# A change to a kernel

A Trainium2 kernel in raw Bass. Each change is traced through the code before it is run; then its result is given, and at the end why.

## The inputs

From the reference program:

~~~python
D_MODEL = 1024
BATCH = 1
SEQ = 128
DEPTH = 2
DEC_BATCH = 1
DEC_SEQ = 512
PAST_LEN = 128
GRID_W = 64
H_A = 4
DK_A = 128
DV_A = 128
CONV_K = 3
CHUNK = 64
H_B = 4
DQK_B = 64
DV_B = 2 * DQK_B
H_C = 8
NOPE_C = 128
ROPE_C = 64
V_C = 128
Q_LORA = 384
KV_LORA = 256
D_FF = 2816
N_EXPERTS = 8
TOP_K = 2
D_FF_EXPERT = 1408
ROPE_BASE = 10000.0
Q_BLOCK = 128
EPS = 1e-6
EVEN_IN_SIZES = (H_A * DK_A, H_A * DK_A, H_A * DV_A, H_A * DV_A, H_A, H_A, H_A, H_A,
                 H_B * 2 * DQK_B, H_B * 2 * DQK_B, H_B * DV_B)
EVEN_IN = sum(EVEN_IN_SIZES)
ODD_IN = Q_LORA + KV_LORA + ROPE_C
kernel_name = 'hybrid_deltanet_diffattn_mla_dit_step'
f32 = jnp.float32
~~~

The reference program's inputs, by name, type and shape:

~~~text
x_prompt: float32 [1, 128, 1024]
x_sample: float32 [1, 512, 1024]
state_delta: float32 [1, 1, 2, 4, 128, 128]
cache_diff_k: float32 [1, 1, 4, 128, 128]
cache_diff_v: float32 [1, 1, 4, 128, 128]
cache_mla_ckv: float32 [1, 1, 128, 256]
cache_mla_krope: float32 [1, 1, 128, 64]
c: float32 [1, 1024]
c_ctx: float32 [1024]
mod_w: float32 [2, 1024, 6144]
mod_b: float32 [2, 6144]
norm_mix: float32 [2, 1024]
norm_ffn: float32 [2, 1024]
final_norm: float32 [1024]
ev_w_in: float32 [1, 1024, 3600]
ev_conv_w: float32 [1, 3, 1536]
ev_a_log: float32 [1, 2, 4]
ev_dt_bias: float32 [1, 2, 4]
ev_onorm: float32 [1, 128]
ev_lambda: float32 [1, 4, 64]
ev_subln: float32 [1, 128]
ev_w_out: float32 [1, 1024, 1024]
ffn_w_gu: float32 [1, 1024, 5632]
ffn_w_down: float32 [1, 2816, 1024]
od_w_in: float32 [1, 1024, 704]
od_q_norm: float32 [1, 384]
od_kv_norm: float32 [1, 256]
od_w_uq: float32 [1, 384, 1536]
od_w_ukv: float32 [1, 256, 2048]
od_w_out: float32 [1, 1024, 1024]
moe_router: float32 [1, 1024, 8]
moe_w_gu: float32 [1, 8, 1024, 2816]
moe_w_down: float32 [1, 8, 1408, 1024]
~~~

## The kernel

This version passes the check below. Parts that the changes do not touch are left out, as marked.

~~~python
from contextlib import ExitStack
import numpy as np
import concourse.bass as bass
from concourse import mybir
ALU = mybir.AluOpType
ACT = mybir.ActivationFunctionType
AX = mybir.AxisListType
F32 = mybir.dt.float32
U32 = mybir.dt.uint32
I32 = mybir.dt.int32
F32R = mybir.dt.float32r
P = 128
D = 1024
KD = D // P
MODS = 2 * 6 * D // 256
MOD_FIRST = 2 * D // 256
SEQ, DEC_SEQ, PAST = 128, 512, 128
T = SEQ + DEC_SEQ
NT = T // P
HT = T // 2
TK = T + PAST
SEGS = ((0, SEQ, 0), (SEQ, T, 1))
H = 4
HC = 8
ROPE = 64
FC = 2816 // P
NE = 8
EC = 1408 // P
WS = 5
WB = 2048
# ... lines 31 to 34 left out
IT = 2 * P
ITEMS = (2 * T + NE * (IT - 1)) // IT
LK = 11
C_ID, C_ONE, C_TRI, C_NEG, C_LVL, C_ROT = 0, 128, 256, 512, 768, 768 + LEVELS * 256
C_IOTA = C_ROT + 128
C_EPS = C_IOTA + IT
# ... lines 41 to 44 left out
S_NORM, S_MODB, S_CONV = 0, 40, 136
S_ONORM, S_SUBLN, S_QN, S_KVN, S_DTB, S_ALOG, S_C = 172, 173, 174, 177, 179, 187, 195
S_COLS = S_C + 16
class Ring:
    def __init__(self, slots):
        self.slots, self.used, self.stages = slots, [0] * slots, {}
    def plan(self, stage, each, turns=1):
        per = [(each - s + self.slots - 1) // self.slots for s in range(self.slots)]
        self.stages[stage] = (list(self.used), per, each, turns)
        self.used = [u + turns * p for u, p in zip(self.used, per)]
    def use(self, stage, j, turn=0):
        before, per, _, _ = self.stages[stage]
        s = j % self.slots
        return s, turn * per[s] + before[s] + j // self.slots
class Steps:
    def __init__(self, eng, sem):
        self.eng, self.sem, self.n, self.off = eng, sem, 0, 0
    def did(self, ins):
        ins.then_inc(self.sem, 1)
        self.n += 1
    def sync(self):
        self.eng.wait_ge(self.sem, self.n + self.off)
    def then(self, ins):
        self.did(ins)
        self.sync()
    def loop(self, turn, each):
        self.start, self.off = self.n, turn * each
    def end(self, each, turns):
        assert self.n - self.start == each, (self.n - self.start, each)
        self.n, self.off = self.start + each * turns, 0
def spread(ap, axis, n):
    v = ap.unsqueeze(axis)
    shape = list(v.shape)
    shape[axis] = n
    return v.broadcast_to(shape)
def attention_items(heads):
    return [(h, t) for h in range(heads) for t in range(NT)]
def attention_plan(heads, streams):
    items = attention_items(heads)
    plan = []
# ... lines 85 to 92 left out
def program(nc, I, O):
    with ExitStack() as ctx:
        def sb(name, shape, dt=F32):
            return ctx.enter_context(nc.sbuf_tensor(name, shape, dt))
        def sem(name):
            return ctx.enter_context(nc.semaphore(name))
        with ExitStack() as plain:
            cst = plain.enter_context(nc.sbuf_tensor("cst", [P, CST], F32))
            wring = plain.enter_context(nc.sbuf_tensor("wring", [P, WS, WB], F32))
            hT = plain.enter_context(nc.sbuf_tensor("hT", [P, KD, T], F32))
            tmp = plain.enter_context(nc.sbuf_tensor("tmp", [P, KD * T], F32))
            arena = plain.enter_context(nc.sbuf_tensor("arena", [P, 25600], F32))
        cst_x = sb("cst_x", [P, CST], F32R)
        wring_x = sb("wring_x", [P, WS, WB], F32R)
        hT_x, tmp_x = sb("hT_x", [P, KD * T], F32R), sb("tmp_x", [P, KD * T], F32R)
        arena_x = sb("arena_x", [P, 25600 - 1024], F32R)
        wslot = [wring[:, s, :] for s in range(WS)] + [cst[:, C_NEG:C_ROT]]
        wslot_x = [wring_x[:, s, :] for s in range(WS)] + [cst_x[:, C_NEG:C_ROT]]
# ... lines 111 to 113 left out
        wsm = sb("wsm", [P, S_COLS])
# ... lines 115 to 119 left out
        modcol = sb("modcol", [P, 12 * 16])
        modA = sb("modA", [P, 4, KD, 2])
        rstd = sb("rstd", [P, T])
# ... lines 123 to 134 stand in the diff
        ident, ones = cst[:, C_ID:C_ID + P], cst[:, C_ONE:C_ONE + P]
        tri = [cst[:, C_TRI + d * P:C_TRI + (d + 1) * P] for d in range(2)]
        rot = cst[:, C_ROT:C_ROT + P]
        iota = cst[:, C_IOTA:C_IOTA + IT]
        eps = cst[:, C_EPS:C_EPS + 1]
        cos, sin = cossin[:, 0, :], cossin[:, 1, :]
        def chunks(base, n, width):
            return arena[:, base:base + n * width].rearrange("p (n w) -> p n w", n=n)
        def exact(base, *shape):
            names = "abc"[:len(shape)]
            return arena_x[:, base:base + int(np.prod(shape))].rearrange(
                f"p ({' '.join(names)}) -> p {' '.join(names)}", **dict(zip(names, shape)))
        xc = xT[:, :].rearrange("p (k t) -> p k t", k=KD)
# ... lines 148 to 157 left out
        Sst = [hT[:, :, :].rearrange("p k t -> p (k t)")[:, i * 1024:(i + 1) * 1024] for i in range(2)]
        crow = rstd[:, 0:KD * 32]
        mrow = hT[:, 3, P:T]
# ... lines 161 to 171 stand in the diff
        dhi = exact((FC + 2) * T, 4, LK * P)
        sg = arena[:, FC * T:(FC + 2) * T].rearrange("p (b t) -> p b t", b=2)
        fhi = exact((FC + 2) * T, 3, WB)
# ... lines 175 to 181 left out
        w_full = [sem(f"w_full{s}") for s in range(WS + 1)]
        ps_full = [sem(f"ps_full{s}") for s in range(4)]
        ps_free = [sem(f"ps_free{s}") for s in range(4)]
# ... lines 185 to 191 stand in the diff
            sem(n) for n in ("csilu_ready", "crow_ready", "lam_ready", "modA_ready"))
        sq_ready, hs_ready, h_ready = (sem(n) for n in ("sq_ready", "hs_ready", "h_ready"))
        conv_ready, qkv_ready, cn_sq, cn_out = (sem(n) for n in ("conv_ready", "qkv_ready", "cn_sq", "cn_out"))
        gate_in, gate_e, gate_l, g_ready = (sem(n) for n in ("gate_in", "gate_e", "gate_l", "g_ready"))
        decay_in, decay_out = sem("decay_in"), sem("decay_out")
        mx_ready, a_ready = sem("mx_ready"), sem("a_ready")
        gb_ready, e_in, e_out, c_ready, dt_ready = (
            sem(n) for n in ("gb_ready", "e_in", "e_out", "c_ready", "dt_ready"))
        s_zero, r_ready, vd_ready = sem("s_zero"), sem("r_ready"), sem("vd_ready")
        os_ready, od_ready, on_ready = sem("os_ready"), sem("od_ready"), sem("on_ready")
# ... lines 202 to 207 stand in the diff
        ahi_ready = sem("ahi_ready")
        whi_ready, wlo_ready, wlo_pool_ready = sem("whi_ready"), sem("wlo_ready"), sem("wlo_pool_ready")
        kv_out, state_out, mla_out, y_out = (sem(n) for n in ("kv_out", "state_out", "mla_out", "y_out"))
        astep = Steps(nc.scalar, act_step)
        R = Ring(4)
# ... lines 213 to 216 left out
        for lv in range(1, LEVELS):
            TRI += [("T1", lv, 0), ("T1", lv, 1), ("mA", lv + 1)]
            for d in range(2):
# ... lines 220 to 228 stand in the diff
                ("cum", 1, 1), ("tri", DL * NT, 1), ("scan", 5 * NT, 1), ("onrm", NT, 1), ("eo", 4, 2),
                ("norm1", 1, 1), ("fgu", 2 * EC, 2), ("fdn", 2, 4),
                ("norm2", 1, 1), ("oi", 7, 1), ("mlan", 2, 1), ("uqn", HC, 1), ("uqr", 8, 1), ("kn", HC, 1),
                ("vv", NT + 1, 1), ("att1", len(plan_c), 1), ("oo", 4, 2),
                ("norm3", 1, 1), ("rt", 1, 1), ("ht", NT, 1), ("cnt", 1, 1), ("moe0", 4, 1),
# ... lines 234 to 240 stand in the diff
            return *R.use(stage, j, turn), ps_full, ps_free
        def filled(last, stage, j, turn=0):
            s, _, written, _ = slot_use(stage, j, turn)
            last.then_inc(written[s], 1)
        def freed(last, stage, j, turn=0):
            s, _, _, free = slot_use(stage, j, turn)
            last.then_inc(free[s], 1)
        def take(stage, j, turn=0):
            s, n, _, free = slot_use(stage, j, turn)
            if not (isinstance(n, int) and n == 0):
                nc.tensor.wait_ge(free[s], n)
            return s
        def full(eng, stage, j, turn=0):
            s, n, written, _ = slot_use(stage, j, turn)
            eng.wait_ge(written[s], n + 1)
            return s
        def done(eng, stage, j, turn=0):
            s, n, _, free = slot_use(stage, j, turn)
            eng.wait_ge(free[s], n + 1)
        W = Ring(WS)
        loads = {
# ... lines 262 to 273 left out
            "uqn": (I["w_uq"][0:2], 1536, 2, 1, lambda j: ("uqn", 4 * j + 3)),
            "uqr": (I["w_uq"][2:3], 1536, 1, 1, lambda j: ("uqr", uq_order.index(("P", 3)))),
            "kn": (I["w_ukv"][0:1], WB, 1, 1, lambda j: ("kn", HC - 1)),
# ... lines 277 to 283 stand in the diff
            if stage == "moe":
                W.slots, W.used = WS + 1, W.used + [0]
            W.plan(stage, each, turns)
# ... lines 287 to 291 left out
        def wuse(stage, j, turn=0):
            before, per, _, _ = W.stages[stage]
            s = j % wslots(stage)
            return s, turn * per[s] + before[s] + j // wslots(stage)
        def block(stage, j, turn=0):
            s, n = wuse(stage, j, turn)
            nc.tensor.wait_ge(w_full[s], 16 * (n + 1))
            return wring[:, s, :]
        def load(sync, stage, j, turn=0, expert=0):
            dram, size, each, _, _ = loads[stage]
            s, n = wuse(stage, j, turn)
            if isinstance(turn, int):
                held = history[s][n - 1] if n else None
            elif j >= wslots(stage):
                held = (stage, j - wslots(stage), turn)
            else:
                held = (stage, max(i for i in range(each) if i % wslots(stage) == s), turn - 1)
            if held:
# ... lines 310 to 321 stand in the diff
        def load_stage(sync, stage):
            each, turns = loads[stage][2:4]
            ahead = min(WS, each)
            for j in range(ahead):
                load(sync, stage, j, 0)
            if turns > 1:
                with sync.Fori(0, turns - 1) as turn:
                    for j in range(ahead, each):
                        load(sync, stage, j, turn)
                    for j in range(ahead):
                        load(sync, stage, j, turn + 1)
            for j in range(ahead, each):
                load(sync, stage, j, turns - 1)
# ... lines 335 to 354 stand in the diff
            return nc.tensor.matmul(out, lhsT, rhs, start=first, stop=last)
        def pe_linear(stage, j, turn, weights, source, n=HT, h_base=None):
# ... lines 357 to 364 left out
            last.then_inc(ps_full[s], 1)
# ... lines 366 to 370 left out
        def pe_lam():
            nc.tensor.wait_ge(consts_in, 16 * 4)
            nc.tensor.wait_ge(lam_ready, 1)
            for i in range(2):
                s = take("lam", i)
                mm(ps[:, s, 0:1], cst[0:64, C_ONE:C_ONE + P], lam_pr[:, i:i + 1], True, True).then_inc(ps_full[s], 1)
# ... lines 377 to 426 left out
        def act_norm(act, n, x_done, meanwhile=lambda: None):
# ... lines 428 to 432 left out
            astep.then(nc.scalar.activation(rstd[:, :].rearrange("p (b n) -> p b n", b=2), pair(s), ACT.Ln,
                                            bias=eps, scale=1.0 / D))
# ... lines 435 to 448 left out
        def pe_norm(n):
            s = take(f"norm{n}", 0)
            for k in range(KD):
                nc.tensor.wait_ge(sq_ready, 8 * n + k + 1)
                for half in range(2):
                    last = nc.tensor.matmul(pair(s)[:, half, :], ones, tc[:, k, half * HT:(half + 1) * HT],
                                            start=(k == 0), stop=(k == KD - 1))
            filled(last, f"norm{n}", 0)
        def dve_norm(dve, st, n):
            done(dve, f"norm{n}", 0)
            if n < 4:
                dve.wait_ge(modA_ready, n + 1)
            for k in range(KD):
                for a, b, c in (SEGS if n < 4 else ((0, T, 0),)):
                    A = modA[:, n, k, c:c + 1] if n < 4 else wsm[:, S_NORM + 32 + k:S_NORM + 33 + k]
                    last = nc.vector.scalar_tensor_tensor(hT[:, k, a:b], xc[:, k, a:b], A, rstd[:, a:b],
                                                          ALU.mult, ALU.mult)
                last.then_inc(hs_ready, 1)
# ... lines 467 to 472 left out
        def act_colnorm(act, stage, groups, base, scale, squared=False):
# ... lines 474 to 576 left out
        def dve_rope(st, raw_in, dst, s, prompt=True):
# ... lines 578 to 650 left out
                        done(nc.tensor, stage, at[("turn", i, 0)])
# ... lines 652 to 907 left out
        def pe_scan():
            nc.tensor.wait_ge(s_zero, 1)
# ... lines 910 to 912 left out
            for i, tiles in enumerate(SCAN):
# ... lines 914 to 916 left out
                for n, base in ((0, H), (1, 0)):
# ... lines 918 to 923 left out
                    last.then_inc(ps_full[s], 1)
# ... lines 925 to 929 left out
                last.then_inc(ps_full[s], 1)
# ... lines 931 to 935 left out
                last.then_inc(ps_full[s], 1)
                nc.tensor.wait_ge(vd_ready, i + 1)
                s = take("scan", 5 * i + 4)
                for j in range(2 * H):
                    r = slice(j * P, (j + 1) * P)
                    last = mm(ps[:, s, r], tok[:, tiles[j // H], (j % H) * P:(j % H + 1) * P], sD[:, r], True, True)
                last.then_inc(ps_full[s], 1)
        def dve_scan(dve, st):
            dve.wait_ge(decay_out, 1)
            seen = set()
            for i, tiles in enumerate(SCAN):
                S = Sst[min(i, 1)]
                def scaled(out, inp, factor):
                    for d, t in enumerate(tiles):
# ... lines 950 to 981 left out
                nc.vector.tensor_tensor(S, S, ps[:, s, :], ALU.add).then_inc(ps_free[s], 1)
# ... lines 983 to 1256 left out
        def dve_router(dve, st):
# ... lines 1258 to 1278 left out
            for t in range(NT):
                dve.wait_ge(hhi_ready, t + 1)
                s, _ = R.use("ht", t)
# ... lines 1282 to 1306 left out
            nc.vector.tensor_copy(item_expert[0:1, ITEMS + 2:2 * ITEMS + 3], bigf[0:1, :]).then_inc(items_ready, 1)
            st.then(nc.vector.tensor_tensor(pos, pos, spread(first_e, 1, NT), ALU.add))
            for i, o in enumerate((oh1, oh2)):
# ... lines 1310 to 1344 stand in the diff
            else:
                nc.tensor.wait_ge(wlo_ready, i * (EC + 6 - len(POOLS)) + len([c for c in range(b + 1) if c not in POOLS]))
# ... lines 1347 to 1354 stand in the diff
                    for k in range(2):
                        for t in range(NT):
                            last = mm(ps[:, s, part * 512 + k * IT:part * 512 + (k + 1) * IT],
                                      x[:, t, (2 * q + k) * P:(2 * q + k + 1) * P], sel[:, t, :], t == 0, t == NT - 1)
                last.then_inc(ps_full[s], 1)
        def act_gathered(act, stage, j, q, turn):
            s = full(act, stage, j, turn)
            nc.scalar.activation(xg[:, q, :, :].rearrange("p r n -> p (r n)"), ps[:, s, :], ACT.Copy
                                 ).then_inc(ps_free[s], 1)
        def pe_item(i, tiles):
            at = ITEM.index
            def turned(j):
                done(nc.tensor, "moe", at(f"gu{j}"), i)
                s = take("moe", at(f"tr{j}"), i)
# ... lines 1369 to 1375 stand in the diff
                    for k in range(KD):
                        for part in range(2):
# ... lines 1378 to 1380 left out
                for m in range(tiles):
                    for k in range(KD):
# ... lines 1383 to 1410 stand in the diff
                            for a in (ahi, alo):
                                mm(ps[:, s, m * 512:(m + 1) * 512], a[:, k, m * P:(m + 1) * P],
                                   w[:, (k % 4) * 512:(k % 4 + 1) * 512], k == 0 and a is ahi, False)
                    w = pe_wlo(blk, i)
                    for k in ks:
# ... lines 1416 to 1437 stand in the diff
                    big = nc.tensor.value_load(item_expert[0:1, bass.ds(i + (ITEMS + 2), 1)], min_val=0, max_val=1)
                    with nc.tensor.If(big > 0):
# ... lines 1440 to 1443 left out
                done(nc.tensor, "moe", j, n - 1)
        def act_moe(act):
            at = ITEM.index
            act.wait_ge(mla_out, 32)
# ... lines 1448 to 1477 stand in the diff
        def dve_alo(dve, j, i):
            dve.wait_ge(ahi_ready, i * EC + (j + 1))
# ... lines 1480 to 1539 stand in the diff
            sync.dma_start(wsm[:, :], I["wsm"]).then_inc(consts_in, 16)
            sync.dma_start(cst[:, 0:C_COLS], I["cst"]).then_inc(consts_in, 16)
            sync.dma_start(lam_in[:, :], I["lam"]).then_inc(consts_in, 16)
            sync.dma_start(cossin[:, :, :], I["cossin"]).then_inc(consts_in, 16)
            for stage in loads:
                if stage == "moe":
                    load_items(sync)
                else:
# ... lines 1548 to 1556 stand in the diff
            pool.dma_start(vB[:, NT, :], I["cv"]).then_inc(caches_in, 16)
            done(pool, "qk", 15)
            pool.dma_start(O["dk"], kT[:, :, 0:SEQ]).then_inc(kv_out, 16)
            done(pool, "vb", 0)
            pool.dma_start(O["dv"], vB[:, 0, :]).then_inc(kv_out, 16)
            full(pool, "vb", NT - 1)
            pool.dma_start(Sst[1], I["state"]).then_inc(state_in, 16)
            pool_delta(pool)
            done(pool, "scan", 4)
            pool.dma_start(O["state"], Sst[0]).then_inc(state_out, 16)
# ... lines 1567 to 1569 left out
            pool.dma_start(ckv[:, :, T:TK], I["cckv"]).then_inc(mla_caches_in, 16)
            pool.dma_start(krT[:, T:TK], I["ckr"]).then_inc(mla_caches_in, 16)
            done(pool, "oi", 6)
# ... lines 1573 to 1578 stand in the diff
            pool.wait_ge(mla_out, 32)
        @block_.scalar
        def _(act):
            act.wait_ge(consts_in, 16 * 4)
            nc.scalar.activation(csilu[:, :], wsm[:, S_C:S_C + 16], ACT.Silu).then_inc(csilu_ready, 1)
            for i in range(2):
                s = full(act, "lam", i)
                nc.scalar.activation(lam_e[:, i:i + 1], ps[:, s, 0:1], ACT.Exp).then_inc(ps_free[s], 1)
            act_norm(act, 0, lambda a, k: a.wait_ge(x_in, 16))
# ... lines 1588 to 1604 left out
            att1[2](act)
# ... lines 1606 to 1613 stand in the diff
            dve.wait_ge(consts_in, 16 * 4)
# ... lines 1615 to 1633 left out
            nc.vector.memset(Sst[0], 0.0).then_inc(s_zero, 1)
# ... lines 1635 to 1648 left out
            att1[1](dve, st)
# ... lines 1650 to 1657 stand in the diff
            pe_mod()
            pe_norm(0)
# ... lines 1660 to 1678 left out
            pe_out("oo")
# ... lines 1680 to 1686 stand in the diff
    from concourse.bass_utils import run_bass_kernel_spmd as _run
# ... lines 1688 to 1693 left out
    def rows(w):
# ... lines 1695 to 1698 left out
    ident = _np.eye(P)
    before = (i[:, None] <= i[None, :]).astype(_np.float64)
# ... lines 1701 to 1716 left out
    half = ROPE // 2
# ... lines 1718 to 1765 left out
    I = {n[3:]: nc.dram_tensor(n, a.shape, F32, kind="ExternalInput").ap() for n, a in arrays.items()}
    O = {n: nc.dram_tensor(f"out_{n}", s, F32, kind="ExternalOutput").ap() for n, s in outs.items()}
# ... lines 1768 to 1778 left out
~~~

## The check

Each version is built for the chip and then run in the instruction-level simulator with its race detector on. The run must end, and the outputs must be finite and agree with the reference within bounds. A version can fail by a data race, a semaphore race, a deadlock, NaN or inf, wrong values, a read of memory that it has not written, or a refusal by the build. The simulator fills memory that was never written with NaN and refuses most reads of bytes that still belong to an earlier tile. The race detector takes semaphore waits and drains, with what follows from them, as order. Queue order serves between TensorE's matmuls and transposes, except in the row-tile case below; on another engine it does not order a compute instruction's write after an earlier compute instruction's read, whatever the distance. It also counts as data races, when nothing orders them, two engines on one PSUM bank and 32-partition quadrant, reads included; two matmuls from different row tiles of one tiling mode into one bank and quadrant; and two Pool instructions in which different Q7 cores both read or both write the same 16 partitions, the cores being counted from each operand's start partition. A wait on an engine's compute instruction covers its earlier compute instructions. Most reads of SBUF or PSUM bytes last written under another tensor's name are refused, padding included.

## Change 1, to the kernel above

~~~diff
--- before.py
+++ after.py
@@ -123,12 +123,13 @@
         gates_sb = sb("gates_sb", [P, 5 * 16])
         dsm = sb("dsm", [P, 7, 2, NT, H])
         att = sb("att", [P, 16])
-        gslot = att[:, 0:2]
+        slot_i = att[:, 0:2 * NT].bitcast(I32).rearrange("p (a t) -> p a t", a=2)
         osd = sb("osd", [P, NT * H])
         item_expert = sb("item_expert", [1, 2 * ITEMS + 3], I32)
         slot_of = sb("slot_of", [P, 2, NT])
+        xs_dram = nc.dram_tensor("xs_rows", ((ITEMS + 1) * IT, D), F32, kind="Internal").ap()
+        ys_dram = nc.dram_tensor("ys_rows", (ITEMS * IT, D), F32, kind="Internal").ap()
         tokw = dsm[:, 0, :, :, 0]
-        inw = osd[:, 0:3 * NT].rearrange("p (a t) -> p a t", a=3)
         ps = ctx.enter_context(nc.psum_tensor("ps", [P, 4, 1024], F32))
         def pair(slot, n=HT):
             return ps[:, slot, :].rearrange("p (b n) -> p b n", b=2)[:, :, 0:n]
@@ -161,11 +162,14 @@
         fh = [v.rearrange("p (k t) -> p k t", k=KD) for v in (tmp_x[:, :], hT_x[:, :])]
         actT = chunks(0, FC, T)
         hhi, hlo = exact(0, NT, D), exact(5120, NT, D)
-        whi = exact(10240, 3, WB)
+        whi = [exact(10240, 3, WB)[:, s, :] for s in range(3)] + [exact(0, 3, WB)[:, s, :] for s in range(3)]
         ahi, alo = exact(16384, EC, IT), exact(19200, EC, IT)
-        sel, selT = exact(22016, NT, IT), exact(23296, 2, T)
+        sel = exact(22016, NT, IT)
+        hrow = [tmp[:, t * D:(t + 1) * D] for t in range(4)] + [arena[:, 23296:24320]]
+        yrow = [tmp[:, h * 1024:(h + 1) * 1024].rearrange("p (m n) -> p m n", m=2) for h in range(2)]
+        xt = tmp[:, 2048:4096].rearrange("p (m c) -> p m c", m=2)
+        yg = chunks(0, 2 * NT, D)
         xg = hT_x[:, 0:4096].rearrange("p (q r n) -> p q r n", q=4, r=2)
-        yhi, ylo = (tmp_x[:, i * 2048:(i + 1) * 2048].rearrange("p (m n) -> p m n", m=2) for i in range(2))
         act_x = exact(0, FC, T)
         act_lead = ([fh[i][:, k, :] for i in range(2) for k in range(KD)] + [exact(21504, 4, T)[:, k, :] for k in range(4)]
                     + [exact(FC * T, 2, T)[:, k, :] for k in range(2)])
@@ -185,7 +189,7 @@
         end_full = [sem(f"end_full{s}") for s in range(4)]
         end_free = [sem(f"end_free{s}") for s in range(4)]
         act_step = sem("act_step")
-        dve_step, dve_end_step = sem("dve_step"), sem("dve_end_step")
+        dve_step = sem("dve_step")
         consts_in, x_in, caches_in, mla_caches_in, state_in = (
             sem(n) for n in ("consts_in", "x_in", "caches_in", "mla_caches_in", "state_in"))
         csilu_ready, crow_ready, lam_ready, modA_ready = (
@@ -202,6 +206,11 @@
         top_ready, top_exp = sem("top_ready"), sem("top_exp")
         hhi_ready, oh_ready, items_ready, sel_ready, silu_ready = (
             sem(n) for n in ("hhi_ready", "oh_ready", "items_ready", "sel_ready", "silu_ready"))
+        hrow_ready, slot_ready, rows_dma, y_rows_out, x_rows_in, xhi_ready, w_used = (
+            sem(n) for n in ("hrow_ready", "slot_ready", "rows_dma", "y_rows_out", "x_rows_in", "xhi_ready", "w_used"))
+        yg_in = [sem(f"yg_in{t}") for t in range(NT)]
+        ya_ready, yc_ready, fsq_ready, out_ready = (
+            sem(n) for n in ("ya_ready", "yc_ready", "fsq_ready", "out_ready"))
         dhi_ready, dlo_ready, lead_ready, left_ready, left_pool_ready = (
             sem(n) for n in ("dhi_ready", "dlo_ready", "lead_ready", "left_ready", "left_pool_ready"))
         hlo_ready, fhi_ready, flo_ready = sem("hlo_ready"), sem("fhi_ready"), sem("flo_ready")
@@ -220,9 +229,8 @@
                 TRI += [("XT", lv, d)] + [("X", lv, d)] * (lv < LEVELS - 1) + [("mB", lv + 1)] * (d == 0)
         DL = len(TRI)
         SCAN = [(0, 0), (1, 4), (2, 3), (3, 2), (4, 1)]
-        ITEM = (["gu0"] + [x for j in range(1, EC) for x in (f"gu{j}", f"tr{j - 1}")]
-                + ["turnP0", "turnP1", "gs", f"tr{EC - 1}", "dn0"] + [f"ga{q}" for q in range(4)]
-                + ["dn1"] + [f"sc{c}" for c in range(KD)])
+        ITEM = (["gu0", "gu1"] + [x for j in range(2, EC) for x in (f"gu{j}", f"tr{j - 2}")]
+                + [f"tr{EC - 2}", "dn0", f"tr{EC - 1}"] + [f"xt{q}" for q in range(4)] + ["dn1"])
         for stage, each, turns in (
                 ("lam", 2, 1), ("mod", 4, MOD_FIRST // 2), ("norm0", 1, 1), ("qkv", 12, 1), ("z", 4, 1), ("gat", 1, 1),
                 ("qk", 16, 1), ("l2", 8, 1), ("vb", NT, 1), ("att0", len(plan_b), 1), ("obn", H, 1),
@@ -234,7 +242,8 @@
                 ("moe", len(ITEM), ITEMS)):
             R.plan(stage, each, turns)
         R_end = Ring(4)
-        R_end.plan("norm4", 1)
+        FIN = ["fx0"] + [x for t in range(1, NT) for x in (f"fx{t}", f"fn{t - 1}")] + [f"fn{NT - 1}"]
+        R_end.plan("fin", len(FIN))
         def slot_use(stage, j, turn=0):
             if stage in R_end.stages:
                 return *R_end.use(stage, j, turn), end_full, end_free
@@ -277,7 +286,7 @@
             "vv": (I["w_ukv"][1:2], WB, 1, 1, lambda j: ("vv", NT)),
             "oo": (I["w_oo"], WB, 2, 2, lambda j: ("oo", 2 * j + 1)),
             "rt": (I["w_rt"], 64, 1, 1, lambda j: ("rt", 0)),
-            "moe": (None, WB, EC + 6, ITEMS, lambda j: ("moe", ITEM.index(f"gu{j}" if j < EC else f"dn{(j - EC) // 3}"))),
+            "moe": (None, WB, EC + 6, ITEMS, None),
         }
         history = [[] for _ in range(WS + 1)]
         for stage, (_, _, each, turns, _) in loads.items():
@@ -310,12 +319,7 @@
                 pstage, pj = loads[held[0]][4](held[1])
                 full(sync, pstage, pj, held[2])
             if stage == "moe":
-                if j < EC:
-                    src = I["w_mgu"][bass.ds(expert * EC + j, 1), :, :]
-                else:
-                    half, part = (j - EC) // 3, (j - EC) % 3
-                    size = 4 * 512 if part < 2 else 3 * 512
-                    src = I["w_mdn"][bass.ds(expert * 2 + half, 1), :, part * WB:part * WB + size]
+                src = I["w_mgu"][bass.ds(expert * EC + j, 1), :, :]
             else:
                 src = dram[bass.ds(turn * each + j, 1), :, 0:size]
             sync.dma_start(wslot[s][:, 0:size], src.rearrange("a p n -> p (a n)")).then_inc(w_full[s], 16)
@@ -335,20 +339,53 @@
         def items_of(eng):
             eng.wait_ge(items_ready, 1)
             return eng.value_load(item_expert[0:1, ITEMS + 1:ITEMS + 2], min_val=2 * T // IT, max_val=ITEMS)
+        def load_moe(sync, j, turn, expert):
+            s, n = wuse("moe", j, turn)
+            at = ITEM.index
+            if j >= WS + 1:
+                full(sync, "moe", at(f"gu{j - WS - 1}"), turn)
+            elif j in (0, 1, 5):
+                full(sync, "moe", at("dn0"), turn - 1)
+            elif j == 4:
+                full(sync, "moe", at("dn1"), turn - 1)
+            else:
+                sync.wait_ge(w_used, (turn - 1) * 2 + (j - 1))
+            if j < EC:
+                src, size = I["w_mgu"][bass.ds(expert * EC + j, 1), :, :], WB
+            else:
+                half, part = (j - EC) // 3, (j - EC) % 3
+                size = wsize(j)
+                src = I["w_mdn"][bass.ds(expert * 2 + half, 1), :, part * WB:part * WB + size]
+            sync.dma_start(wslot[s][:, 0:size], src.rearrange("a p n -> p (a n)")).then_inc(w_full[s], 16)
         def load_items(sync):
             n = items_of(sync)
+            at = ITEM.index
             e = expert_of(sync, 0)
             for j in range(WS + 1):
                 load(sync, "moe", j, 0, e)
             with sync.Fori(0, ITEMS) as turn:
                 with sync.If(turn < n):
                     e = expert_of(sync, turn)
-                    for j in range(WS + 1, EC + 6):
-                        load(sync, "moe", j, turn, e)
-                with sync.If(turn + 1 < n):
+                    for j in range(WS + 1, EC):
+                        load_moe(sync, j, turn, e)
+                    sync.wait_ge(rows_dma, 16 * 2 * NT)
+                    full(sync, "moe", at("xt3"), turn - 1)
+                    sync.dma_start(xt, xs_dram[bass.ds((turn + 1) * IT, IT), :].rearrange("(m p) c -> p m c", p=P)
+                                   ).then_inc(x_rows_in, 16)
+                    for j in range(EC, EC + 6):
+                        load_moe(sync, j, turn, e)
                     e = expert_of(sync, turn + 1)
-                    for j in range(WS + 1):
-                        load(sync, "moe", j, turn + 1, e)
+                    for j in (0, 1, 5):
+                        load_moe(sync, j, turn + 1, e)
+                    store_y(sync, 0, turn)
+                    for j in (2, 3, 4):
+                        load_moe(sync, j, turn + 1, e)
+                    store_y(sync, 1, turn)
+        def store_y(sync, half, turn):
+            done(sync, "moe", ITEM.index(f"dn{half}"), turn)
+            sync.dma_start(
+                ys_dram[bass.ds(turn * IT, IT), half * 512:(half + 1) * 512].rearrange("(m p) c -> p m c", p=P),
+                yrow[half]).then_inc(y_rows_out, 16)
         def expert_of(sync, item):
             return sync.value_load(item_expert[0:1, bass.ds(item, 1)], min_val=0, max_val=NE - 1)
         def mm(out, lhsT, rhs, first, last):
@@ -1310,35 +1347,37 @@
                 st.then(nc.vector.tensor_tensor(prd, pos, o, ALU.mult))
                 st.then(nc.vector.tensor_reduce(slot_of[:, i, :], prd, AX.X, ALU.add))
             dve_select(st)
+            nc.vector.tensor_copy(slot_i[:, :, :], slot_of[:, :, :]).then_inc(slot_ready, 1)
         def dve_select(st):
-            w2 = inw[:, 1:3, :]
             for t in range(NT):
                 last = nc.vector.tensor_scalar(sel[:, t, :], iota, slot_of[:, 0, t:t + 1], None, ALU.is_equal)
-            st.then(nc.vector.tensor_scalar(w2, slot_of[:, :, :], 0.0, None, ALU.is_ge))
-            st.then(nc.vector.scalar_tensor_tensor(w2, slot_of[:, :, :], float(IT), w2, ALU.is_lt, ALU.mult))
-            st.then(nc.vector.tensor_tensor(w2, w2, tokw[:, :, :], ALU.mult))
-            nc.vector.tensor_tensor(inw[:, 0, :], inw[:, 1, :], inw[:, 2, :], ALU.add)
+            st.then(last)
             for t in range(NT):
                 last = nc.vector.scalar_tensor_tensor(sel[:, t, :], iota, slot_of[:, 1, t:t + 1],
                                                       sel[:, t, :].bitcast(F32), ALU.is_equal, ALU.add)
             last.then_inc(sel_ready, 1)
         def wsize(b):
             return 3 * 512 if b in (EC + 2, EC + 5) else WB
-        def product(b):
-            return f"gu{b}" if b < EC else f"dn{(b - EC) // 3}"
         def act_whi(act, b, i):
-            act.wait_ge(w_full[wuse("moe", b, i)[0]], 16 * (wuse("moe", b, i)[1] + 1))
-            full(act, "moe", ITEM.index(product(b - 3 if b >= 3 else EC + 6 - (2, 1, 3)[b])), i if b >= 3 else i - 1)
-            nc.scalar.activation(whi[:, b % 3, 0:wsize(b)], wslot[wuse("moe", b, i)[0]][:, 0:wsize(b)], ACT.Copy
-                                 ).then_inc(whi_ready, 1)
+            s, n = wuse("moe", b, i)
+            act.wait_ge(w_full[s], 16 * (n + 1))
+            if b >= WS + 1:
+                full(act, "moe", ITEM.index(f"gu{b - WS - 1}"), i)
+            elif b in (0, 1, 5):
+                full(act, "moe", ITEM.index("dn0"), i - 1)
+            elif b in (3, 4):
+                full(act, "moe", ITEM.index("dn1"), i - 1)
+            elif not isinstance(i, int):
+                act.wait_ge(w_used, (i - 1) * 2 + 1)
+            nc.scalar.activation(whi[b % 6][:, 0:wsize(b)], wslot[s][:, 0:wsize(b)], ACT.Copy).then_inc(whi_ready, 1)
         def write_wlo(eng, b, i, ready):
             eng.wait_ge(whi_ready, i * (EC + 6) + (b + 1))
             s, size = wuse("moe", b, i)[0], wsize(b)
-            eng.tensor_tensor(wslot_x[s][:, 0:size], wslot[s][:, 0:size], whi[:, b % 3, 0:wsize(b)].bitcast(F32), ALU.subtract
+            eng.tensor_tensor(wslot_x[s][:, 0:size], wslot[s][:, 0:size], whi[b % 6][:, 0:size].bitcast(F32), ALU.subtract
                               ).then_inc(ready, 1)
         def pe_whi(b, i):
             nc.tensor.wait_ge(whi_ready, i * (EC + 6) + (b + 1))
-            return whi[:, b % 3, :]
+            return whi[b % 6]
         def pe_wlo(b, i):
             if b in POOLS:
                 nc.tensor.wait_ge(wlo_pool_ready, i * len(POOLS) + (POOLS.index(b) + 1))
@@ -1347,8 +1386,8 @@
             return wslot_x[wuse("moe", b, i)[0]]
         def xpart(part, k):
             return xg[:, k // 2, part, (k % 2) * IT:(k % 2 + 1) * IT]
-        def pe_gather(stage, base, turn, item):
-            nc.tensor.wait_ge(sel_ready, item + 1)
+        def pe_gather(stage, base, turn):
+            nc.tensor.wait_ge(sel_ready, 1)
             for q in range(4):
                 s = take(stage, base + q, turn)
                 for part, x in enumerate((hhi, hlo)):
@@ -1369,7 +1408,7 @@
                 for m in range(tiles):
                     last = nc.tensor.transpose(ps[:, s, m * P:(m + 1) * P], actf[:, j % 2, m, :], ident)
                 last.then_inc(ps_full[s], 1)
-            done(nc.tensor, "moe", at("ga3"), i - 1)
+            done(nc.tensor, "moe", at("xt3"), i - 1)
             for j in range(EC):
                 w, s = pe_whi(j, i), take("moe", at(f"gu{j}"), i)
                 for m in range(tiles):
@@ -1383,28 +1422,17 @@
                         last = mm(ps[:, s, m * 512:m * 512 + 256], xpart(0, k)[:, m * P:(m + 1) * P],
                                   w[:, k * 256:(k + 1) * 256], False, k == KD - 1)
                 last.then_inc(ps_full[s], 1)
-                if j:
-                    turned(j - 1)
-            for m in range(2):
-                s = take("moe", at(f"turnP{m}"), i)
-                for t in range(NT):
-                    last = nc.tensor.transpose(ps[:, s, t * P:(t + 1) * P],
-                                               sel[:, t, m * P:(m + 1) * P].bitcast(F32), ident)
-                last.then_inc(ps_full[s], 1)
-            s = take("moe", at("gs"), i)
-            for m in range(2):
-                for t in range(NT):
-                    last = mm(ps[:, s, m:m + 1], sel[:, t, m * P:(m + 1) * P].bitcast(F32), inw[:, 0, t:t + 1],
-                              t == 0, t == NT - 1)
-            last.then_inc(ps_full[s], 1)
-            turned(EC - 1)
-            done(nc.tensor, "moe", at(f"tr{EC - 1}"), i)
+                if j >= 2:
+                    turned(j - 2)
+            turned(EC - 2)
             for half in range(2):
                 if half == 1:
-                    pe_gather("moe", at("ga0"), i, i + 1)
+                    pe_turn_x(i)
                 s = take("moe", at(f"dn{half}"), i)
                 for b in range(3):
                     blk, ks = EC + 3 * half + b, range(4 * b, min(4 * b + 4, EC))
+                    if half == 0:
+                        done(nc.tensor, "moe", at(f"tr{ks[-1]}"), i)
                     w = pe_whi(blk, i)
                     for k in ks:
                         for m in range(tiles):
@@ -1416,22 +1444,24 @@
                         for m in range(tiles):
                             last = mm(ps[:, s, m * 512:(m + 1) * 512], ahi[:, k, m * P:(m + 1) * P],
                                       w[:, (k % 4) * 512:(k % 4 + 1) * 512], False, k == EC - 1)
+                    if half == 0 and b == 0:
+                        turned(EC - 1)
+                    if half == 1 and b < 2:
+                        last.then_inc(w_used, 1)
                 last.then_inc(ps_full[s], 1)
-            for c in range(KD):
-                if c % 4 == 0:
-                    done(nc.tensor, "moe", at(f"dn{c // 4}"), i)
-                s = take("moe", at(f"sc{c}"), i)
-                for half in range(2):
-                    for m in range(tiles):
-                        for part, y in enumerate((yhi, ylo)):
-                            last = mm(pair(s)[:, half, :], y[:, m, c * P:(c + 1) * P],
-                                      selT[:, m, half * HT:(half + 1) * HT], m + part == 0, m == tiles - 1 and part == 1)
+        def pe_turn_x(i):
+            nc.tensor.wait_ge(x_rows_in, i * 16 + 16)
+            for q in range(4):
+                s = take("moe", ITEM.index(f"xt{q}"), i)
+                for k in range(2):
+                    for m in range(2):
+                        last = nc.tensor.transpose(ps[:, s, k * IT + m * P:k * IT + (m + 1) * P],
+                                                   xt[:, m, (2 * q + k) * P:(2 * q + k + 1) * P], ident)
                 last.then_inc(ps_full[s], 1)
         def pe_moe():
             done(nc.tensor, "ht", NT - 1)
-            pe_gather("moe0", 0, 0, 0)
+            pe_gather("moe0", 0, 0)
             done(nc.tensor, "moe0", 3)
-            at = ITEM.index
             n = items_of(nc.tensor)
             with nc.Fori(0, ITEMS, engines=(mybir.EngineType.PE,), hint_back_edge=True) as i:
                 with nc.tensor.If(i < n):
@@ -1448,30 +1478,43 @@
             for t in range(NT):
                 s = full(act, "ht", t)
                 nc.scalar.activation(hhi[:, t, :], ps[:, s, :], ACT.Copy).then_inc(hhi_ready, 1)
+            for b in range(3):
+                act_whi(act, b, 0)
             for q in range(4):
                 act_gathered(act, "moe0", q, q, 0)
+            act.wait_ge(hrow_ready, NT)
             n = items_of(act)
             with act.Fori(0, ITEMS) as i:
                 with act.If(i < n):
-                    act_whi(act, 0, i)
-                    act_whi(act, 1, i)
                     for j in range(EC):
-                        act_whi(act, j + 2, i)
-                        done(act, "moe", at(f"gu{j - 2 if j >= 2 else EC - 1 - j}"), i if j >= 2 else i - 1)
+                        if j >= 2:
+                            done(act, "moe", at(f"gu{j - 2}"), i)
+                        else:
+                            done(act, "moe", at(f"gu{EC - 2 + j}"), i - 1)
                         s = full(act, "moe", at(f"gu{j}"), i)
                         nc.scalar.activation(sgE[:, j % 2, :, :], pair(s, P), ACT.Silu).then_inc(silu_ready, 1)
-                        if j:
-                            act_ahi(act, j - 1, i)
-                    act_whi(act, EC + 2, i)
+                        act_whi(act, j + 3, i)
+                        if j >= 2:
+                            act_ahi(act, j - 2, i)
+                    act_whi(act, EC + 3, i)
+                    act_ahi(act, EC - 2, i)
+                    act_whi(act, EC + 4, i)
                     act_ahi(act, EC - 1, i)
-                    act_whi(act, EC + 3, i)
-                    act_gathered(act, "moe", at("ga0"), 0, i)
-                    act_whi(act, EC + 4, i)
-                    act_gathered(act, "moe", at("ga1"), 1, i)
+                    act_xhi(act, 0, i)
+                    act_xhi(act, 1, i)
                     act_whi(act, EC + 5, i)
-                    act_gathered(act, "moe", at("ga2"), 2, i)
-                    act_gathered(act, "moe", at("ga3"), 3, i)
-            return n
+                    act_xhi(act, 2, i)
+                    act_xhi(act, 3, i)
+                    for b in range(3):
+                        act_whi(act, b, i + 1)
+        def act_xhi(act, q, i):
+            s = full(act, "moe", ITEM.index(f"xt{q}"), i)
+            nc.scalar.activation(xg[:, q, 0, :], ps[:, s, 0:2 * IT], ACT.Copy).then_inc(xhi_ready, 1)
+        def dve_xlo(dve, q, i):
+            dve.wait_ge(xhi_ready, i * 4 + (q + 1))
+            s, _ = R.use("moe", ITEM.index(f"xt{q}"), i)
+            nc.vector.tensor_tensor(xg[:, q, 1, :], ps[:, s, 0:2 * IT], xg[:, q, 0, :].bitcast(F32), ALU.subtract
+                                    ).then_inc(ps_free[s], 1)
         def act_ahi(act, j, i):
             s = full(act, "moe", ITEM.index(f"tr{j}"), i)
             nc.scalar.activation(ahi[:, j, :], ps[:, s, 0:IT], ACT.Copy).then_inc(ahi_ready, 1)
@@ -1480,60 +1523,134 @@
             s, _ = R.use("moe", ITEM.index(f"tr{j}"), i)
             nc.vector.tensor_tensor(alo[:, j, :], ps[:, s, 0:IT], ahi[:, j, :].bitcast(F32), ALU.subtract
                                     ).then_inc(ps_free[s], 1)
+        def pool_rows(pool):
+            for t in range(NT):
+                done(pool, "ht", t)
+                nc.gpsimd.tensor_tensor(hrow[t], hhi[:, t, :].bitcast(F32), hlo[:, t, :].bitcast(F32), ALU.add
+                                        ).then_inc(hrow_ready, 1)
+            pool.wait_ge(hrow_ready, NT)
+            pool.wait_ge(slot_ready, 1)
+            for t in range(NT):
+                for a in range(2):
+                    pool.indirect_dma_start(
+                        out=xs_dram, out_offset=bass.IndirectOffsetOnAxis(ap=slot_i[:, a, t:t + 1], axis=0),
+                        in_=hrow[t], in_offset=None).then_inc(rows_dma, 16)
         def pool_moe(pool):
             n = items_of(pool)
             with pool.Fori(0, ITEMS) as i:
                 with pool.If(i < n):
                     for b in POOLS:
                         write_wlo(pool, b, i, wlo_pool_ready)
-        def dve_results(dve, st, half, i):
-            s, c = full(dve, "moe", ITEM.index(f"dn{half}"), i), slice(half * 512, (half + 1) * 512)
-            for m in range(2):
-                last = nc.vector.tensor_scalar(yhi[:, m, c], ps[:, s, m * 512:(m + 1) * 512],
-                                               gslot[:, m:m + 1], None, ALU.mult)
-            st.then(last)
-            for m in range(2):
-                last = nc.vector.scalar_tensor_tensor(ylo[:, m, c], ps[:, s, m * 512:(m + 1) * 512],
-                                                      gslot[:, m:m + 1], yhi[:, m, c].bitcast(F32), ALU.mult, ALU.subtract)
-            last.then_inc(ps_free[s], 1)
-        def dve_moe(dve, st):
+            pool.wait_ge(y_rows_out, n * 32)
+            for t in range(NT):
+                for a in range(2):
+                    pool.indirect_dma_start(
+                        out=yg[:, 2 * t + a, :], out_offset=None, in_=ys_dram,
+                        in_offset=bass.IndirectOffsetOnAxis(ap=slot_i[:, a, t:t + 1], axis=0)).then_inc(yg_in[t], 16)
+        def dve_y(dve, half, i):
+            s = full(dve, "moe", ITEM.index(f"dn{half}"), i)
+            dve.wait_ge(rows_dma, 16 * 2 * NT)
+            dve.wait_ge(y_rows_out, i * 32)
+            nc.vector.tensor_copy(yrow[half], ps[:, s, :].rearrange("p (m n) -> p m n", m=2)).then_inc(ps_free[s], 1)
+        def dve_moe(dve):
             at = ITEM.index
             n = items_of(dve)
             with dve.Fori(0, ITEMS) as i:
                 with dve.If(i < n):
-                    st.loop(i, 6)
                     for j in range(EC):
                         if j + 2 not in POOLS:
                             write_wlo(dve, j + 2, i, wlo_ready)
+                        if j >= 3:
+                            dve_alo(dve, j - 3, i)
+                        dve.wait_ge(silu_ready, i * EC + (j + 1))
                         if j >= 2:
-                            dve_alo(dve, j - 2, i)
-                        dve.wait_ge(silu_ready, i * EC + (j + 1))
+                            full(dve, "moe", at(f"tr{j - 2}"), i)
                         s, _ = R.use("moe", at(f"gu{j}"), i)
                         nc.vector.tensor_tensor(actf[:, j % 2, :, :], sgE[:, j % 2, :, :],
                                                 ps[:, s, :].rearrange("p (m n) -> p m n", m=2)[:, :, P:2 * P], ALU.mult
                                                 ).then_inc(ps_free[s], 1)
+                    dve_alo(dve, EC - 3, i)
+                    write_wlo(dve, EC + 3, i, wlo_ready)
                     dve_alo(dve, EC - 2, i)
-                    for m in range(2):
-                        s = full(dve, "moe", at(f"turnP{m}"), i)
-                        nc.vector.tensor_copy(selT[:, m, :], ps[:, s, 0:T]).then_inc(ps_free[s], 1)
-                    s = full(dve, "moe", at("gs"), i)
-                    nc.vector.tensor_copy(gslot[:, :], ps[:, s, 0:2]).then_inc(ps_free[s], 1)
                     dve_alo(dve, EC - 1, i)
-                    done(dve, "moe", at("gs"), i)
-                    st.then(nc.vector.tensor_scalar(slot_of[:, :, :], slot_of[:, :, :], float(-IT), None, ALU.add))
-                    dve_select(st)
-                    dve_results(dve, st, 0, i)
-                    for b in range(EC + 3, EC + 6):
-                        write_wlo(dve, b, i, wlo_ready)
-                    dve_results(dve, st, 1, i)
-                    for c in range(KD):
-                        s = full(dve, "moe", at(f"sc{c}"), i)
-                        for a, b, grp in ((0, SEQ, 0), (SEQ, HT, 1), (HT, T, 1)):
-                            last = nc.vector.scalar_tensor_tensor(
-                                xc[:, c, a:b], pair(s)[:, a // HT, a % HT:(b - 1) % HT + 1],
-                                modcol[:, 11 * 16 + 2 * c + grp:11 * 16 + 2 * c + grp + 1], xc[:, c, a:b],
-                                ALU.mult, ALU.add)
-                        last.then_inc(ps_free[s], 1)
+                    write_wlo(dve, EC + 4, i, wlo_ready)
+                    dve_xlo(dve, 0, i)
+                    dve_xlo(dve, 1, i)
+                    dve_y(dve, 0, i)
+                    write_wlo(dve, EC + 5, i, wlo_ready)
+                    dve_xlo(dve, 2, i)
+                    dve_xlo(dve, 3, i)
+                    dve_y(dve, 1, i)
+        def tile(t):
+            return slice(t * P, (t + 1) * P)
+        fsq = [tmp[:, b * D:(b + 1) * D].rearrange("p (k c) -> p k c", k=KD) for b in range(2)]
+        def act_fin(act):
+            at = FIN.index
+            def weigh(t):
+                act.wait_ge(yg_in[t], 32)
+                nc.scalar.activation(yg[:, 2 * t, :], yg[:, 2 * t, :], ACT.Copy, scale=tokw[:, 0, t:t + 1]
+                                     ).then_inc(ya_ready, 1)
+            weigh(0)
+            weigh(1)
+            for t in range(NT):
+                done(act, "fin", at(f"fx{t}"))
+                if t >= 2:
+                    full(act, "fin", at(f"fn{t - 2}"))
+                nc.scalar.activation(fsq[t % 2], xc[:, :, tile(t)], ACT.Square).then_inc(fsq_ready, 1)
+                if t + 2 < NT:
+                    weigh(t + 2)
+                s = full(act, "fin", at(f"fn{t}"))
+                astep.then(nc.scalar.activation(rstd[:, tile(t)], ps[:, s, 0:P], ACT.Ln, bias=eps, scale=1.0 / D))
+                freed(nc.scalar.activation(rstd[:, tile(t)], rstd[:, tile(t)], ACT.Exp, scale=-0.5),
+                      "fin", at(f"fn{t}"))
+        def pe_fin():
+            for what in FIN:
+                t, s = int(what[2:]), take("fin", FIN.index(what))
+                if what[:2] == "fx":
+                    nc.tensor.wait_ge(yc_ready, t + 1)
+                    for k in range(KD):
+                        last = nc.tensor.transpose(ps[:, s, k * P:(k + 1) * P], yg[:, 2 * t, k * P:(k + 1) * P], ident)
+                else:
+                    nc.tensor.wait_ge(fsq_ready, t + 1)
+                    for k in range(KD):
+                        last = mm(ps[:, s, 0:P], ones, fsq[t % 2][:, k, :], k == 0, k == KD - 1)
+                filled(last, "fin", FIN.index(what))
+        def dve_fin(dve):
+            at = FIN.index
+            def add(t):
+                dve.wait_ge(ya_ready, t + 1)
+                nc.vector.scalar_tensor_tensor(yg[:, 2 * t, :], yg[:, 2 * t + 1, :], tokw[:, 1, t:t + 1],
+                                               yg[:, 2 * t, :], ALU.mult, ALU.add).then_inc(yc_ready, 1)
+            def scale_out(t):
+                done(dve, "fin", at(f"fn{t}"))
+                for k in range(KD):
+                    last = nc.vector.scalar_tensor_tensor(hT[:, k, tile(t)], xc[:, k, tile(t)],
+                                                          wsm[:, S_NORM + 32 + k:S_NORM + 33 + k], rstd[:, tile(t)],
+                                                          ALU.mult, ALU.mult)
+                last.then_inc(out_ready, 1)
+            add(0)
+            for t in range(NT):
+                if t + 1 < NT:
+                    add(t + 1)
+                s = full(dve, "fin", at(f"fx{t}"))
+                grp = min(t, 1)
+                for k in range(KD):
+                    last = nc.vector.scalar_tensor_tensor(
+                        xc[:, k, tile(t)], ps[:, s, k * P:(k + 1) * P],
+                        modcol[:, 11 * 16 + 2 * k + grp:11 * 16 + 2 * k + grp + 1], xc[:, k, tile(t)],
+                        ALU.mult, ALU.add)
+                freed(last, "fin", at(f"fx{t}"))
+                if t:
+                    done(dve, "fin", at(f"fx{t - 1}"))
+                    scale_out(t - 1)
+            done(dve, "fin", at(f"fx{NT - 1}"))
+            scale_out(NT - 1)
+        def sync_fin(sync):
+            y = O["y"].rearrange("p (k t) -> p k t", k=KD)
+            for t in range(NT):
+                sync.wait_ge(out_ready, t + 1)
+                sync.dma_start(y[:, :, tile(t)], hT[:, :, tile(t)]).then_inc(y_out, 16)
+            sync.wait_ge(y_out, 16 * NT)
         block_ = ctx.enter_context(nc.Block())
         @block_.sync
         def _(sync):
@@ -1548,9 +1665,7 @@
                     load_stage(sync, stage)
                 if stage == "mod":
                     sync.dma_start(xT[:, :], I["x"]).then_inc(x_in, 16)
-            sync.wait_ge(hs_ready, 8 * 5)
-            sync.dma_start(O["y"], hT[:, :, :].rearrange("p k t -> p (k t)")).then_inc(y_out, 16)
-            sync.wait_ge(y_out, 16)
+            sync_fin(sync)
         @block_.gpsimd
         def _(pool):
             pool.dma_start(kT[:, :, T:TK], I["ck"]).then_inc(caches_in, 16)
@@ -1573,6 +1688,7 @@
             pool.dma_start(O["kr"], krT[0:ROPE, 0:SEQ]).then_inc(mla_out, 16)
             pool.wait_ge(cn_out, 14)
             pool.dma_start(O["ckv"], ckv[:, :, 0:SEQ]).then_inc(mla_out, 16)
+            pool_rows(pool)
             pool_moe(pool)
             pool.wait_ge(kv_out, 32)
             pool.wait_ge(state_out, 16)
@@ -1606,8 +1722,8 @@
             act_norm(act, 3, lambda a, k: done(a, "oo", k % 4, k // 4))
             act.wait_ge(top_ready, 1)
             nc.scalar.activation(tw, tw, ACT.Exp).then_inc(top_exp, 1)
-            n = act_moe(act)
-            act_norm(act, 4, lambda a, k: k == 0 and done(a, "moe", ITEM.index(f"sc{KD - 1}"), n - 1))
+            act_moe(act)
+            act_fin(act)
         @block_.vector
         def _(dve):
             st = Steps(dve, dve_step)
@@ -1650,8 +1766,8 @@
             dve_residual(dve, "oo", 4, 2, 8)
             dve_norm(dve, st, 3)
             dve_router(dve, st)
-            dve_moe(dve, st)
-            dve_norm(dve, Steps(dve, dve_end_step), 4)
+            dve_moe(dve)
+            dve_fin(dve)
         @block_.tensor
         def _(pe):
             pe_lam()
@@ -1680,7 +1796,7 @@
             pe_norm(3)
             pe_router()
             pe_moe()
-            pe_norm(4)
+            pe_fin()
 def kernel(**inputs):
     import numpy as _np
     import concourse.bacc as _bacc
~~~

### Trace

1. Hunks in order.
 - Buffers: `gslot` and `inw` go. `slot_i` (int32 view of `att`), `xs_dram` ((ITEMS+1)*IT rows) and `ys_dram` arrive.
 - Views: `whi` has six slots, three of them over `hhi`/`hlo`. `hrow[0]` to `hrow[3]`, `yrow` and `xt` sit in `tmp`, `hrow[4]` and `yg` in `arena`; `selT`, `yhi` and `ylo` go.
 - Semaphores: `dve_end_step` goes; `rows_dma`, `x_rows_in`, `y_rows_out`, `w_used`, `xhi_ready`, `yg_in` and others arrive.
 - `ITEM` is reordered, and `fin` replaces `norm4`.
 - Sync: `load_moe` replaces `load` inside the loop, with an `xt` load and `store_y`.
 - DVE selection: one `sel` for item 0 only, then the `slot_i` copy.
 - PE/ACT/DVE item loop: two tiles of lag, `xt` transposes, no per-item scatter.
 - Pool: scatters rows before the items and gathers results after.
 - Tail: `act_fin`, `pe_fin`, `dve_fin`, `sync_fin` per tile.

2. Sizes. ITEMS = (1280 + 8*255)//256 = 12, so `xs_dram` has 13*256 = 3328 rows and `ys_dram` 3072. `sel` ends at 22016+1280 = 23296, where `hrow[4]` begins; it ends at 24320, inside both arena names. `tmp` has 5120 columns: `hrow` uses 0..4096, `yrow` 0..2048, `xt` 2048..4096. These fit.

3. Does `whi[3]` overwrite `hhi` too early? It covers columns 0..2048. ACT first runs `act_whi(act, 3, 0)` inside the loop, after `act.wait_ge(hrow_ready, NT)` and after all four `act_gathered` waits. Pool's reads and PE's gather reads have then finished, so this closes.

4. Weight slots. EC = 11 gives 17 blocks over 6 slots: slots 0..4 hold three blocks per turn, slot 5 two. Next-turn blocks 0, 1, 5 replace 12, 13, 11 (`dn0`); block 2 replaces 14, 3 replaces 15, 4 replaces 16. For turn+1 the wait is `turn*2 + (j-1)`: 1 for block 2 and 2 for block 3 at turn 0. PE increments `w_used` after blocks 14 and 15. Block 4 waits on `dn1`. Each replacement waits for the PE read it follows.

5. `whi` slots use the same `b % 6`. Block 16 waits on `gu10`, block 6 on `gu0`; blocks 3 and 4 wait conservatively on `dn1`. At item 0, integer index 0 skips the `w_used` wait for block 2, whose slot is fresh. Closed.

6. PSUM ring order. `ITEM` has 20 + 3 + 4 + 1 = 28 entries. PE issues gu0, gu1, gu2, tr0, ..., gu10, tr8, tr9, dn0, tr10 (inside dn0), xt0..3, dn1, as listed. For dn0, b=2 waits on `tr10` being freed by `dve_alo(10)`, which needs `act_ahi(10)`; neither waits on dn0. DVE then runs wlo 15, xlo 0, 1, dn0, wlo 16, and ACT supplies block 16 after xhi 1. No cycle appears.

7. Double buffers. At j=0 ACT waits for `gu9` of the previous item, although `sgE[0]` was last read for `gu10`. Does that race? ACT's `act_ahi(EC-1)` in that item waited on `tr10`, and PE issued `tr10` only after `done` of `gu10`. The DVE read is covered. `actf[0]` is covered likewise by `dve_alo(10)`.

8. `y_rows_out` holds several DMAs. Could `store_y(0, i)` fill the count for an unfinished `store_y(1, i-1)`? `dve_y(0, i)` waits for 32*i before freeing dn0, and the first store of item i waits on that free. Only 2*i stores exist at that wait, so the count is exact, and `dve_y(1, i)` follows it on DVE. The Trainium skill's DMA page warns about such sharing; here the full total is required.

9. `xt` lifetime. Sync waits for `rows_dma` >= 160 (ten scatters of 16) before overwriting `hrow[2]` and `hrow[3]`, and for `xt3` of turn-1 before reloading. `dve_y` also waits for 160 before overwriting `hrow[0]` and `hrow[1]`. Closed.

10. Who writes the bytes that `xt` reads? The only writers of `xs_dram` are the ten scatters `out=xs_dram ... in_=hrow[t]`. Each writes 128 rows, so 1280 rows in all, one per token and choice. Nothing fills the rest. The sync engine reads whole items: `xs_dram[bass.ds((turn + 1) * IT, IT), :]`.

11. First trip: turn 0 reads rows 256..511. An expert's count is padded up to its last item, so any item not full contains rows without a token. The old path made zeros there, because a `sel` column matched no token. The new path reads the DRAM row as it stands. A middle trip is the same at each expert's end.

12. Last trip: turn = n-1 reads rows n*256..n*256+255, whatever the routing. Items 0..n-1 hold all slots, so no scatter targets item n, and none of these 256 rows is written. The former guard `with sync.If(turn + 1 < n)` is gone, and the extra item in (ITEMS+1)*IT only keeps the address in bounds.

13. Is the read harmless because its result is discarded? For item n the result is unused, and padding rows stay in their own token rows down to `ys_dram`, where the final gather names real slots only. However, PE transposes `xt`, and ACT and DVE read it into `xg`. In padded items it continues through `gu`, Silu and `dn`. The simulator fills never-written memory with NaN, and for a load like this one a read of it is itself a failure.

14. The same dropped guard makes `expert_of(sync, turn + 1)` read entry n of `item_expert`. The lines that write that entry are left out, so it stays open and carries no weight.

15. Tail. `act_fin` weighs after `yg_in[t]` >= 32, and Pool gathers after n*32. FIN order fx0, fx1, fn0, fx2, fn1, ... matches DVE's add, update, `scale_out(t-1)`. The in-place `xc` update is followed by `done(..., fx{t-1})` before reuse. `fsq[t % 2]` waits on `fn{t-2}`. Ordered throughout.

16. Weighing. Ring order, slot reuse and the tail close by named waits. The open fault is the load of `xs_dram` rows that no instruction writes: certain on the last item, and likely earlier on padding. The forecast is a read of never-written memory. NaN on the way is the near alternative, and a pass remains possible only if internal DRAM is treated as initialised.

Verdict before the run: it reads memory that it has not written, or goes out of bounds (chance of passing: 27 in 100).

### Result

The version produced NaN or inf.

~~~text
NonfiniteError: xs_rows has 214016 nan elements, 81.640625%
~~~

## Trying a fix

Step 11 of the trace found this fault. The percentage gives a block of 256 * 1024 = 262144 elements; 214016 are NaN, which is 209 rows, so 47 rows were scattered: a padded item, not step 12's empty one. Both kinds need finite rows before the scatters.

~~~diff
--- before.py
+++ after.py
@@ -209,4 +209,5 @@
         hrow_ready, slot_ready, rows_dma, y_rows_out, x_rows_in, xhi_ready, w_used = (
             sem(n) for n in ("hrow_ready", "slot_ready", "rows_dma", "y_rows_out", "x_rows_in", "xhi_ready", "w_used"))
+        zrow_ready, zrows_dma = sem("zrow_ready"), sem("zrows_dma")
         yg_in = [sem(f"yg_in{t}") for t in range(NT)]
         ya_ready, yc_ready, fsq_ready, out_ready = (
@@ -1525,4 +1526,11 @@
                                     ).then_inc(ps_free[s], 1)
         def pool_rows(pool):
+            done(pool, "ht", 0)
+            nc.gpsimd.memset(hrow[0], 0.0).then_inc(zrow_ready, 1)
+            pool.wait_ge(zrow_ready, 1)
+            blocks = range(IT // P, (ITEMS + 1) * IT // P)
+            for m in blocks:
+                pool.dma_start(xs_dram[m * P:(m + 1) * P, :], hrow[0]).then_inc(zrows_dma, 16)
+            pool.wait_ge(zrows_dma, 16 * len(blocks))
             for t in range(NT):
                 done(pool, "ht", t)
~~~

24 copies of a zeroed `hrow[0]` fill rows 256 to 3327, all that `xt` can read. Pool waits for 384 before it rewrites `hrow[0]` or scatters, and the readers' wait on `rows_dma` carries that order on. No SBUF is added, only two semaphores. The memset takes the place where `hrow[0]` was first written. The main risk is a fault hidden so far, such as entry n of `item_expert` or a race in the item loop or the tail. Chance of passing: 77 in 100.

The patched version passed the check.

The run confirms that finite rows from IT on are enough for the simulator; the patched version was not run on a chip. The patch cures the fault: the 24 copies write all that `xt` can load. It gives up an overlap: Pool starts the first `hrow` sum only after the copies are complete. A source outside `hrow` would let the fill start earlier. The empty last item is still loaded, now as zeros.

## Why change 1 failed

The deciding rule comes from the check: never-written memory holds NaN. Before the change each item's rows were built on the chip by the product with `sel`, which wrote every column, so no load of `x` rows from DRAM could meet unwritten bytes.

On a chip those rows hold whatever was there (not run). Finite leftovers would stay in rows no gather selects; a leftover NaN could spread if the transpose is the product with identity that the Trainium skill's TensorE page gives. Harm is unclear.

The trace in hindsight. The cause was right, but the reported kind was not: the forecast was a refused read, and the run reported NaN, which step 16 kept as "the near alternative". Steps 10 and 11 decided it.

Step 13's "a read of it is itself a failure" holds: the message names `xs_rows`, the source of the load, so the read failed the run, though under the NaN kind. Step 13's "padding rows stay in their own token rows" is unsupported if the transpose is the product `in.T @ identity` that the Trainium skill's TensorE page gives: that sums over the rows, so NaN in one would reach others.

Step 5's "conservatively" fits block 3 alone: block 4 takes the `whi` slot of block 16, whose reads end only with `dn1`.

Step 12's empty item is not the load reported. The patched version still reads that item, now zeroed, and keeps `expert_of(sync, turn + 1)`, so step 14's doubt did not fail in the simulator.

To carry over. When a change replaces an on-chip gather, which gave zeros for padding slots, by a scatter to DRAM and a load of whole blocks, count the rows scattered against the rows loaded and find who writes the rest.
